# A change to a kernel

A Trainium2 kernel in raw Bass. Each change is traced through the code before it is run; then its result is given, and at the end why.

## The inputs

From the reference program:

~~~python
D_MODEL = 1024
BATCH = 1
SEQ = 512
DEPTH = 2
GRID_W = 64
CTX_LEN = 256
BLK = 128
ROPE_BASE = 10000.0
NORM_EPS = 1e-6
A_HEADS = 8
A_KV_HEADS = 2
A_HD = 64
A_WINDOW = 128
B_HEADS = 4
B_HD = 128
B_CHUNK = 128
B_FORGET_BIAS = 3.0
C_HEADS = 4
C_Q_LORA = 512
C_KV_LORA = 256
C_NOPE = 128
C_ROPE = 64
C_VD = 128
D_HEADS = 4
D_HD = 64
D_VD = 2 * D_HD
N_BRANCH = 4
BRANCH_W = 512
FFN_HIDDEN = ((8 * D_MODEL + 3 * 256 - 1) // (3 * 256)) * 256
IN_SPLITS = (A_HEADS * A_HD, A_KV_HEADS * A_HD, A_KV_HEADS * A_HD,
             B_HEADS * B_HD, B_HEADS * B_HD, B_HEADS * B_HD, 4 * B_HEADS, B_HEADS * B_HD,
             C_Q_LORA, C_KV_LORA, C_ROPE,
             D_HEADS * 2 * D_HD, D_HEADS * 2 * D_HD, D_HEADS * D_VD,
             N_BRANCH * D_MODEL)
IN_OFFSETS = tuple(int(o) for o in np.cumsum(IN_SPLITS)[:-1])
D_IN = sum(IN_SPLITS)
kernel_name = 'hybrid_gated_parallel_mixer_dit'
_drawn_inputs = setup_inputs
def setup_inputs(seed: int = 0) -> dict:
    key = jax.random.key(seed)
    ks = iter(jax.random.split(key, 32))
    f32 = jnp.float32
    def nrm(shape, scale):
        return jax.random.normal(next(ks), shape, f32) * scale
    def gain(shape):
        return 1.0 + nrm(shape, 0.05)
    L = DEPTH
    forget_offset = jnp.repeat(jnp.array([0.0, B_FORGET_BIAS, 0.0, B_FORGET_BIAS], f32), B_HEADS)
    return {
        'x': nrm((BATCH, SEQ, D_MODEL), 1.0),
        'c': nrm((BATCH, D_MODEL), 1.0),
        'ctx': nrm((BATCH, CTX_LEN, D_MODEL), 1.0),
        'c_ctx': nrm((D_MODEL,), 1.0),
        'w_mod': nrm((L, D_MODEL, 6 * D_MODEL), 0.5 * D_MODEL ** -0.5),
        'b_mod': nrm((L, 6 * D_MODEL), 0.01),
        'g_mix_pre': gain((L, D_MODEL)),
        'g_mix_post': gain((L, D_MODEL)),
        'g_ffn_pre': gain((L, D_MODEL)),
        'g_ffn_post': gain((L, D_MODEL)),
        'w_in': nrm((L, D_MODEL, D_IN), D_MODEL ** -0.5),
        'a_sink': nrm((L, A_HEADS), 1.0),
        'b_gate_bias': nrm((L, 4 * B_HEADS), 0.1) + forget_offset,
        'c_g_q': gain((L, C_Q_LORA)),
        'c_g_kv': gain((L, C_KV_LORA)),
        'c_w_uq': nrm((L, C_Q_LORA, C_HEADS * (C_NOPE + C_ROPE)), C_Q_LORA ** -0.5),
        'c_w_uk': nrm((L, C_KV_LORA, C_HEADS * C_NOPE), C_KV_LORA ** -0.5),
        'c_w_uv': nrm((L, C_KV_LORA, C_HEADS * C_VD), C_KV_LORA ** -0.5),
        'd_lam_q1': nrm((L, D_HD), 0.1),
        'd_lam_k1': nrm((L, D_HD), 0.1),
        'd_lam_q2': nrm((L, D_HD), 0.1),
        'd_lam_k2': nrm((L, D_HD), 0.1),
        'd_g_sub': gain((L, D_VD)),
        'w_branch': nrm((L, N_BRANCH, BRANCH_W, D_MODEL), BRANCH_W ** -0.5),
        'w_out': nrm((L, D_MODEL, D_MODEL), D_MODEL ** -0.5),
        'w_gate_up': nrm((L, D_MODEL, 2 * FFN_HIDDEN), D_MODEL ** -0.5),
        'w_down': nrm((L, FFN_HIDDEN, D_MODEL), FFN_HIDDEN ** -0.5),
    }
def setup_inputs(seed=0):
    import zlib
    import numpy as np
    out = dict(_drawn_inputs(seed))
    spreads = {}
    factors = {'a_sink': 200.0,
     'c_g_q': 8.0,
     'c_g_kv': 8.0,
     'd_lam_q1': 5.803,
     'd_lam_k1': 200.0,
     'd_lam_q2': 30.207,
     'd_g_sub': 16.793}
    for name, (base, spread) in spreads.items():
        noise = np.random.default_rng([zlib.crc32(name.encode()), seed]).standard_normal(out[name].shape)
        drawn = base * np.exp(spread * noise) if base else spread * noise
        out[name] = jnp.asarray(drawn.astype(out[name].dtype))
    for name, factor in factors.items():
        out[name] = (out[name] * factor).astype(out[name].dtype)
    return out
~~~

## The kernel

This version passes the check below. Parts that the changes do not touch are left out, as marked.

~~~python
# ... lines 1 to 4 stand in the diff
ALU = mybir.AluOpType
ACT = mybir.ActivationFunctionType
AX = mybir.AxisListType.X
F32 = mybir.dt.float32
F32R = mybir.dt.float32r
BF16 = mybir.dt.bfloat16
P = 128
D_MODEL, SEQ, CTX_LEN, DEPTH, GRID_W, ROPE_BASE = 1024, 512, 256, 2, 64, 10000.0
TOK = CTX_LEN + SEQ
NT = TOK // P
CT = CTX_LEN // P
KD = D_MODEL // P
EPS = 1e-6
A_HEADS, A_HD, A_GROUP = 8, 64, 4
HEADS = 4
HD = 128
C_NOPE, C_ROPE = 128, 64
# ... lines 22 to 24 left out
BW = 512
# ... lines 26 to 28 left out
COL, _at = {}, 0
for _name, _width in SPLITS.items():
    COL[_name] = _at
# ... lines 32 to 38 left out
UNIT = 2048
WT = TOK
# ... lines 41 to 43 left out
class Group:
    def __init__(self, layer, name, n, nt, kc, lat, x, kind, dst=None):
        self.layer, self.name, self.n, self.nt, self.kc, self.lat = layer, name, n, nt, kc, lat
        self.x, self.kind, self.dst = x, kind, dst
        self.last = self.early = False
# ... lines 49 to 55 stand in the diff
    def __init__(self, layer, first, end, per, b0, tile):
        self.layer, self.first, self.end, self.per, self.b0, self.tile = layer, first, end, per, b0, tile
# ... lines 58 to 61 left out
def plan():
    phases = [("setup", 0, None), ("load_x", 0, None), ("mod", 0, None)]
    for l in range(DEPTH):
        q = l == DEPTH - 1
        gemm = lambda *groups: phases.append(("gemm", l, list(groups)))
        phases.append(("norm_mix", l, None))
        gemm(Group(l, "misc", 1, 2, KD, False, "u", "copy", [31, 26]),
# ... lines 69 to 81 stand in the diff
        attend_and_merge("a", 0)
        gemm(Group(l, "c_kv", 1, 2, KD, False, "u", "copy", 12), Group(l, "c_q", 2, 2, KD, q, "u", "copy", 8))
        phases.append(("norm_c", l, None))
# ... lines 85 to 101 left out
    last = None
# ... lines 103 to 106 left out
            tile += g.n * g.nt * (g.halves if g.kind == "fill" else 1)
# ... lines 108 to 110 left out
    last.last = True
    for before, (kind, _, groups) in zip(phases, phases[1:]):
        if before[0] in ("norm_mix", "norm_ffn", "split_merged"):
# ... lines 114 to 116 left out
    for at, name, l, first, end, tile in ((0, "misc", 0, 8, 15, 4), (0, "d_q", 0, 15, 21, 20), (0, "w_out", 0, 21, 24, 24),
                                          (0, "up0", 1, 0, 11, 0), (1, "misc", 1, 11, 18, 4), (1, "d_q", 1, 18, 24, 20)):
# ... lines 119 to 121 left out
def pairs(eng, g, body, peel=False):
    whole = g.n // 2
    first = whole if g.name in SQUARED else 1 if peel or g.early else 0
    end = whole - (1 if g.last and g.n % 2 == 0 else 0)
    for it in range(first if end - first > 1 else 0):
# ... lines 127 to 132 left out
    else:
# ... lines 134 to 139 stand in the diff
    return 12 if l == DEPTH - 1 else (12, 12, 24)[i % 3]
def fill_done(l, kind, i):
    return sum(fill_quota(l, kind, j) for j in range(i + 1)) // (3 * KD)
# ... lines 143 to 147 left out
def mlstm_steps(l):
    back = list(range(CT))[::-1] + list(range(CT, NT))[::-1]
    seen, out = set(), []
    for f, b in zip(range(NT), back):
        for d, c in ((0, f), (1, b)):
            want = c >= CT or l < DEPTH - 1
            out.append((d, c, want, c not in seen))
            if want:
                seen.add(c)
    return out
def build(nc, x, c, ctx_in, c_ctx, w_mod, b_mod, g_mix_pre, g_mix_post, g_ffn_pre, g_ffn_post, w_in, a_sink,
          b_gate_bias, c_g_q, c_g_kv, c_w_uq, c_w_uk, c_w_uv, d_lam_q1, d_lam_k1, d_lam_q2, d_lam_k2, d_g_sub,
          w_branch, w_out, w_gate_up, w_down, rope_cos, rope_sin, out):
    phases, n_units, background = plan()
    stack = ExitStack()
    with stack:
        def sb(name, shape, dt=F32):
            return stack.enter_context(nc.sbuf_tensor(name, shape, dt))
        def sem(name):
            return stack.enter_context(nc.semaphore(name))
        ident, ones = sb("ident", [P, P]), sb("ones", [P, P])
# ... lines 169 to 186 left out
        gates = sb("gates", [P, NT, 16])
# ... lines 188 to 196 left out
        b_ws, b_den = sb("b_ws", [P, HEADS]), sb("b_den", [P, HEADS])
        u_hi, u_lo = sb("u_hi", [P, KD, WT], F32R), sb("u_lo", [P, KD, WT], F32R)
        u_base = nc.sbuf_base - 2 * KD * WT * 4
        w_raw = [sb(f"w_raw{i}", [P, UNIT]) for i in range(2)]
        w_hi = [sb(f"w_hi{i}", [P, UNIT], F32R) for i in range(2)]
        w_lo = [sb(f"w_lo{i}", [P, UNIT], F32R) for i in range(2)]
        NX = 33
        space = sb("space", [P, NX, WT])
# ... lines 205 to 208 left out
        def words(tile, n):
            return space[:, tile:tile + (n + WT - 1) // WT, :].rearrange("p a b -> p (a b)")[:, 0:n]
# ... lines 211 to 221 left out
        def back_part(bk, slot):
            return words(bk.tile, 2 * UNIT + 1024)[:, 2 * UNIT + slot * 512:2 * UNIT + slot * 512 + 512].rearrange(
                "p (s n) -> p s n", s=2)
        vec_rows = space[:, 29, WT - DEPTH * P:WT].rearrange("p (l n) -> p l n", l=DEPTH)
# ... lines 226 to 232 stand in the diff
        b_wts, b_kws = (B_TMP[:, i * BW:(i + 1) * BW].rearrange("p (h n) -> p h n", h=HEADS) for i in range(2))
        b_t1, b_num = (B_TMP[:, 2 * BW + i * 516:2 * BW + (i + 1) * 516].rearrange("p (h n) -> p h n", h=HEADS)
                       for i in range(2))
        v_tok = words(20, NT * BW).rearrange("p (t n) -> p t n", t=NT)
        av_tok = words(17, NT * P).rearrange("p (t n) -> p t n", t=NT)
        y_tok = {k: [space[:, i, 0:BW] for i in (30, 24 if k == "a" else 31)] for k in "acd"}
# ... lines 239 to 244 stand in the diff
        vectors_in, scalars_in, bcast_in = sem("vectors_in"), sem("scalars_in"), sem("bcast_in")
# ... lines 246 to 249 left out
        w_landed = [sem(f"w_landed{i}") for i in range(2)]
        w_hi_done, w_lo_done = sem("w_hi_done"), sem("w_lo_done")
        acc_ready = sem("acc_ready")
        acc_free = [sem("acc_free0"), sem("acc_free1")]
# ... lines 254 to 262 left out
        h_loaded, h_stored, x_loaded = sem("h_loaded"), sem("h_stored"), [sem(f"x_loaded{t}") for t in range(NT)]
# ... lines 264 to 269 left out
        pt_ready, pt_copied, pv_ready, y_copied = (sem("pt_ready"), sem("pt_copied"), sem("pv_ready"),
# ... lines 271 to 276 stand in the diff
        m_wqk, m_wt, m_wts, m_kws = sem("m_wqk"), sem("m_wt"), sem("m_wts"), sem("m_kws")
# ... lines 278 to 295 left out
                self.eng.wait_ge(phase_end, 4 * self.n)
# ... lines 297 to 302 stand in the diff
            return ps[:, 2 * slot, 0:SEQ] if lat else ps[:, 2 * slot:2 * slot + 2, 0:TOK // 2]
# ... lines 304 to 309 left out
        def dst_tile(g, it, s, j):
            if isinstance(g.dst, list):
                return g.dst[j]
            return g.dst + g.nt * s + j + 2 * g.nt * it
        class Counts:
# ... lines 315 to 321 stand in the diff
            if kind == "norm_mix":
# ... lines 323 to 418 left out
        def _(sp):
# ... lines 420 to 430 left out
            def load_unit(g, it, s):
# ... lines 432 to 465 left out
                elif name.startswith("uq"):
                    width, first = (C_NOPE, 0) if name == "uq_nope" else (C_ROPE, C_NOPE)
# ... lines 468 to 482 left out
                elif name.startswith("down"):
                    half = int(name[4:])
                    src = w_down[l, half * HALF * P:(half + 1) * HALF * P].rearrange("(k p) n -> p k n", p=P)
                    quarters(raw[:, 0:HALF * P].rearrange("p (k n) -> p k n", k=HALF), src[:, :, cols(0, P, P)])
# ... lines 487 to 493 stand in the diff
            tokens = [ctx_in[0, t * P:(t + 1) * P, :] for t in range(CT)] + \
                     [x[0, t * P:(t + 1) * P, :] for t in range(SEQ // P)]
            for t in range(NT):
                sp.dma_start(x_tok[:, t, :], tokens[t]).then_inc(x_loaded[t], 16)
            load_vectors(sp, 1)
            sp.wait_ge(vectors_in, 16 * 10 * DEPTH)
# ... lines 500 to 506 left out
            for index, phase in enumerate(phases):
                groups = groups_of(phase)
# ... lines 509 to 530 left out
        def _(pe):
# ... lines 532 to 586 left out
            def gemm(groups, bk):
                for g in groups:
                    if g.name == "branch1":
                        pe.wait_ge(y_split, HEADS * (n.ysp + 1))
                        n.ysp += 1
                    pairs(pe, g, lambda it, s: gemm_unit(g, it, s, bk, g.u0 - groups[0].u0), peel=bk is not None)
                if bk is not None:
                    for i in bk.rest(sum(g.n for g in groups) - 1):
                        back_unit(bk, 0, i)
# ... lines 596 to 611 left out
            def transposes(blocks):
                for src, t in blocks:
                    if n.tr >= 2:
                        pe.wait_ge(tr_copied, n.tr - 1)
                    for i, tile in enumerate(src):
                        last = nc.tensor.transpose(ps[:, 4 + n.tr % 2, i * P:(i + 1) * P],
# ... lines 618 to 624 stand in the diff
                    wv = [w[:, 0:g.kc * g.nt * P].rearrange("p (k n) -> p k n", k=g.kc)
                          for w in (w_hi[slot], w_lo[slot])]
                    pe.wait_ge(w_lo_done, g.u0 + v + 1)
# ... lines 628 to 638 stand in the diff
                                        last.then_inc(acc_ready, 1)
                                    yield
            def attend(l, kind, g):
# ... lines 642 to 648 stand in the diff
                        if n.map >= 2:
                            pe.wait_ge(probs_ready, n.map - 1)
                        b0 = 2 * (n.map % 2)
                        for at, a, b in runs:
                            bank, col = b0 + at // 512, at % 512
                            here = [m for m in masks if at <= m[0] < at + b - a]
                            for pi, (lhs, rhs) in enumerate(prods):
                                last = nc.tensor.matmul(ps[:, bank, col:col + b - a], lhs, rhs(a, b), start=pi == 0,
                                                        stop=pi == len(prods) - 1 and not here)
                            for mi, (mat, d) in enumerate(here):
                                mc = mat % 512
                                last = nc.tensor.matmul(ps[:, bank, mc:mc + P], ident_b[:, :], mask_b[:, d, :],
                                                        start=False, stop=mi == len(here) - 1)
                        last.then_inc(scores_ready, 1)
                        n.map += 1
                def probs_t(i):
                    _, keys = job_maps(l, kind, *jobs[i])
# ... lines 666 to 674 left out
                    first = (len(keys) + 1) // 2
# ... lines 676 to 717 left out
                tile_t(len(jobs) - 1)
# ... lines 719 to 726 stand in the diff
                    if i:
# ... lines 728 to 734 stand in the diff
                        for h in range(HEADS):
# ... lines 736 to 760 stand in the diff
                            pe.wait_ge(m_num, w)
                        for h in range(HEADS):
                            at = (h % 2) * (HD + 1)
# ... lines 764 to 767 left out
                        for h in range(HEADS):
                            at = (h % 2) * (HD + 1)
                            last = nc.tensor.matmul(ps[:, 6 + h // 2, at:at + HD + 1], space[:, 12 + h, cs],
# ... lines 771 to 776 stand in the diff
                    pe.wait_ge(m_kws, i + 1)
                    for h in range(HEADS):
                        at = (h % 2) * (HD + 1)
# ... lines 780 to 784 left out
            for index, (kind, l, arg) in enumerate(phases):
                if kind == "gemm":
                    gemm(arg, background.get(index))
                elif kind == "mod":
                    pe.wait_ge(vectors_in, 16 * 10 * DEPTH)
                    for ll in range(DEPTH):
                        nc.tensor.transpose(ps[:, ll, 0:N_ROWS], vec_rows[0:N_ROWS, ll, :],
                                            ident[0:N_ROWS, 0:N_ROWS]).then_inc(tr_ready, 1)
# ... lines 793 to 825 left out
                elif kind.startswith("prep_"):
                    if kind != "prep_b":
                        transposes(v_blocks(kind, l))
                    else:
# ... lines 830 to 833 left out
                                             lf[:, d].rearrange("p t h -> p (t h)"), start=True, stop=True)
# ... lines 835 to 841 stand in the diff
                            pe.wait_ge(tr_copied, n.tr - 1)
# ... lines 843 to 861 left out
        def _(act):
            ph, n, own = Phases(act), Counts(), Order(act, act_step)
            A = nc.scalar.activation
            def split(g, it, s):
                slot, u = (g.u0 + s + 1) % 2, g.u0 + s + 2 * it + 1
                if isinstance(u, int) and u >= n_units:
                    return
                act.wait_ge(w_landed[slot], 64 * ((g.u0 + s + 1) // 2 + 1) + 64 * it)
                if not (isinstance(u, int) and u < 2):
# ... lines 871 to 878 stand in the diff
                if g.name == "w_out" and 2 * it + s == 2:
                    act.dma_start(space[:, 0:8, :], h_dram[:, :, :]).then_inc(h_loaded, 16)
                    n.h_in += 1
                for j in range(g.nt):
                    t = g.t0 + g.nt * s + j
                    if g.kind == "swiglu":
                        if j == 0:
                            act.wait_ge(acc_ready, t + 1 + g.nt * 2 * it)
# ... lines 887 to 889 left out
                            A(tile_at(30 + s, g.lat), acc(t % 2, g.lat), ACT.Silu).then_inc(gate_silu, 1)
                            act.wait_ge(gate_silu, hid + 1)
                            act.sem_inc(acc_free[t % 2], 1)
                    elif g.kind in ("copy", "sigmoid"):
                        act.wait_ge(acc_ready, t + 1 + g.nt * 2 * it)
                        if g.name in SQUARED:
                            square(g.nt * (2 * it + s) + j, MIX_SCR, g.lat, acc(t % 2, g.lat), tile_at)
                        A(tile_at(dst_tile(g, it, s, j), g.lat), acc(t % 2, g.lat),
                          ACT.Copy if g.kind == "copy" else ACT.Sigmoid).then_inc(acc_free[t % 2], 1)
# ... lines 899 to 903 left out
            def gemm(l, groups):
                if groups[-1].name == "branch1":
                    for h in range(HEADS):
                        A(y_hi[:, h, toks(groups[0].lat)], space[:, 16 + h, toks(groups[0].lat)],
                          ACT.Copy).then_inc(y_hi_done, 1)
                elif groups[-1].kind == "merge":
                    tok = toks(groups[-1].lat)
                    act.dma_start(space[:, 20:28, tok], m_dram[:, :, tok]).then_inc(m_loaded, 16)
                kind = ROPES_OF.get(groups[0].name)
                if kind is not None:
                    cos, sin, _, _ = rope_space(kind)
                    act.dma_start(cos, rope_cos).then_inc(rope_in, 16)
                    act.dma_start(sin, rope_sin).then_inc(rope_in, 16)
                    n.rope += len(rope_list(kind, l))
                for g in groups:
                    pairs(act, g, lambda it, s: gemm_unit(g, it, s), peel=g.kind == "swiglu")
                g = groups[-1]
                if g.kind == "merge" and g.dst[0] != 3:
                    if g.dst[0] == 1:
                        act.wait_ge(branch_gated, g.m0 + KD)
                    else:
                        n.added += KD
                        act.wait_ge(branch_added, n.added)
                    act.dma_start(m_dram[:, :, toks(g.lat)], space[:, 0:8, toks(g.lat)]).then_inc(m_stored, 16)
                    n.parked += 1
                elif g.kind == "merge":
                    n.added += KD
# ... lines 931 to 971 left out
            def attend(l, kind, g):
# ... lines 973 to 976 left out
                def fill_split(i):
                    v, at = i // span, i % span
                    u = g.u0 + v + 1
                    slot = u % 2
                    if at == 0:
                        act.wait_ge(w_landed[slot], 64 * (u // 2 + 1))
                        act.wait_ge(acc_ready, g.t0 + chunks * v)
                    if at < 2:
                        part = slice(at * (UNIT // 2), (at + 1) * (UNIT // 2))
                        last = A(w_hi[slot][:, part], w_raw[slot][:, part], ACT.Copy)
                    if at == 1:
                        last.then_inc(w_hi_done, 1)
                def fill_evict(c):
                    t = g.t0 + c
                    act.wait_ge(acc_ready, t + 1)
                    if c == 0:
                        act.wait_ge(m_stored, 16 * n.parked)
                    tile, cols = c // g.halves, fill_cols(g, c % g.halves)
                    A(space[:, tile, cols], ps[:, FILL_BANK, 0:cols.stop - cols.start],
                      ACT.Copy).then_inc(acc_free[t % 2], 1)
# ... lines 997 to 1020 left out
                def yt_copy():
                    act.wait_ge(yt_ready, n.yt + 1)
                    t = yt_tiles[n.yt - yt0]
                    dst = y_hi[:, :, t * P:(t + 1) * P]
                    src = ps[:, 4, :].rearrange("p (h n) -> p h n", h=4)
                    if kind == "d":
                        A(dst, src, ACT.Copy, scale=g_sub[:, l:l + 1]).then_inc(yt_hi, 1)
                    else:
                        A(dst, src, ACT.Copy).then_inc(yt_hi, 1)
# ... lines 1030 to 1032 left out
                evicted = 0
                exps(0)
                for i in range(len(jobs)):
# ... lines 1036 to 1043 left out
                    pt_copy(i)
                    if i + 1 < len(jobs):
# ... lines 1046 to 1053 stand in the diff
                        act.wait_ge(m_dm, n.lstm_e + 1)
                        A(b_w[i % 2], b_dm[i % 2], ACT.Exp).then_inc(m_w, 1)
                        n.lstm_e += 1
# ... lines 1057 to 1069 stand in the diff
            for index, (kind, l, arg) in enumerate(phases):
                if kind == "gemm":
                    gemm(l, arg)
                elif kind == "setup":
                    load_vectors(act, 0)
                    act.wait_ge(w_landed[0], 64)
                    A(w_hi[0][:, :], w_raw[0][:, :], ACT.Copy).then_inc(w_hi_done, 1)
                elif kind == "mod":
                    act.wait_ge(tr_ready, n.tr + DEPTH)
                    for ll in range(DEPTH):
                        A(vec[:, ll, :], ps[:, ll, 0:N_ROWS], ACT.Copy).then_inc(tr_copied, 1)
# ... lines 1081 to 1112 left out
                elif kind.startswith("prep_"):
                    blocks = v_blocks(kind, l)
                    for i, (srcs, t) in enumerate(blocks):
                        act.wait_ge(tr_ready, n.tr + 1)
                        bank = ps[:, 4 + n.tr % 2, :]
                        if kind == "prep_b" and len(srcs) == 4:
                            A(vaug[:, t, :, 0:HD], bank.rearrange("p (h n) -> p h n", h=HEADS),
                              ACT.Copy).then_inc(tr_copied, 1)
                        elif kind == "prep_b":
                            A(gates[:, t, :], bank[:, 0:16], ACT.Copy).then_inc(tr_copied, 1)
                        elif kind == "prep_a":
                            A(av_tok[:, t, :], bank[:, 0:P], ACT.Copy).then_inc(tr_copied, 1)
                        else:
                            A(v_tok[:, t, :], bank, ACT.Copy).then_inc(tr_copied, 1)
                        n.tr += 1
                    if kind == "prep_b":
                        act.wait_ge(lf_abs, DEPTH + l + 1)
                        own.did(A(ls[:, :, :, :], ls[:, :, :, :], ACT.Exp, scale=-1.0))
                        own.wait()
                        A(ls[:, :, :, :], ls[:, :, :, :], ACT.Ln, bias=1.0).then_inc(lf_log, 1)
                        act.wait_ge(rope_done, n.rope)
                        act.dma_start(space[0:64, 32, :], space[64:P, 32, :]).then_inc(dup_in, 16)
# ... lines 1135 to 1143 stand in the diff
                    for k in range(KD):
                        A(u_hi[:, k, toks(l == DEPTH - 1)], space[:, k, toks(l == DEPTH - 1)],
                          ACT.Copy).then_inc(split_hi, 1)
                    split(phases[index + 1][2][0], 0, 0)
                elif kind == "store":
                    for t in range(SEQ // P):
                        act.wait_ge(tr_copied, n.tr + 2 * (t + 1))
                        act.dma_start(out[0, t * P:(t + 1) * P, :], space[:, 16 + 2 * t:18 + 2 * t, :].rearrange(
                            "p a b -> p (a b)")[:, 0:D_MODEL]).then_inc(out_stored, 16)
                ph.end()
        @block.vector
        def _(dve):
            ph, n, own = Phases(dve), Counts(), Order(dve, dve_step)
            V = nc.vector
            def split(g, it, s):
                slot, u = (g.u0 + s + 1) % 2, g.u0 + s + 2 * it + 1
                if isinstance(u, int) and u >= n_units:
                    return
                dve.wait_ge(w_hi_done, u + 1)
                V.tensor_tensor(w_lo[slot][:, :], w_raw[slot][:, :], w_hi[slot][:, :].bitcast(F32),
                                ALU.subtract).then_inc(w_lo_done, 1)
            def gemm_unit(g, it, s, bk, at):
# ... lines 1166 to 1171 left out
                for j in range(g.nt):
                    t = g.t0 + g.nt * s + j
                    if g.kind == "swiglu" and j == 1:
                        dve.wait_ge(acc_ready, t + 1 + g.nt * 2 * it)
# ... lines 1176 to 1180 left out
                        dve.sem_inc(acc_free[t % 2], 1)
                    elif g.kind == "add":
                        dve.wait_ge(acc_ready, t + 1 + g.nt * 2 * it)
                        dst = tile_at(dst_tile(g, it, s, j), g.lat)
                        V.tensor_tensor(dst, dst, acc(t % 2, g.lat), ALU.add).then_inc(acc_free[t % 2], 1)
                    elif g.kind == "merge":
                        i, _ = g.dst
                        tile = g.nt * (2 * it + s) + j
                        dve.wait_ge(acc_ready, t + 1)
# ... lines 1190 to 1202 stand in the diff
            def scalars():
                dve.wait_ge(bcast_in, 16 * 6 * DEPTH)
# ... lines 1205 to 1223 left out
            def back_sums(bk, it, i):
                q = bk.b0 + i + 2 * bk.per * it
                slot = (bk.b0 + i) % 2
# ... lines 1227 to 1334 left out
            def attend(l, kind, g):
# ... lines 1336 to 1342 left out
                def fill_split(i):
                    v, at = i // span, i % span - 2
                    u = g.u0 + v + 1
                    slot = u % 2
                    if at == 0:
                        dve.wait_ge(w_hi_done, u + 1)
                    if 0 <= at < parts:
                        part = slice(at * (UNIT // parts), (at + 1) * (UNIT // parts))
                        last = V.tensor_tensor(w_lo[slot][:, part], w_raw[slot][:, part],
                                               w_hi[slot][:, part].bitcast(F32), ALU.subtract)
                    if at == parts - 1:
                        last.then_inc(w_lo_done, 1)
# ... lines 1355 to 1475 left out
                finish(len(jobs) - 1)
# ... lines 1477 to 1483 stand in the diff
                own.did(V.memset(m_st[:, :, :], 0.0))
                own.did(V.memset(vaug[:, :, :, HD:HD + 1], 1.0))
                own.wait()
                steps = mlstm_steps(l)
                def diagonal(k):
                    d, ch, _, _ = steps[k]
                    V.tensor_tensor(b_diag[(n.lstm + k) % 2], ident[:, :].unsqueeze(1).to_broadcast([P, HEADS, P]),
                                    bc(r_in[:, d, ch, :], P), ALU.mult).then_inc(m_diag, 1)
                def maxima(k):
                    d, ch, want, _ = steps[k]
                    i, r, m = n.lstm + k, r_in[:, d, ch, :], m_st[:, d, :]
                    dm, arg = b_dm[i % 2], b_arg[:, i % 2]
# ... lines 1496 to 1520 left out
                for k, (d, ch, want, first) in enumerate(steps):
# ... lines 1522 to 1525 left out
                    if want:
                        dve.wait_ge(m_w, w + 1)
                        dve.wait_ge(m_scores, w + 1)
                        V.scalar_tensor_tensor(weights, ps[:, 1, :], HD ** -0.5, weights, ALU.mult,
                                               ALU.mult).then_inc(m_wqk, 1)
                    dve.wait_ge(m_ex, i + 1)
# ... lines 1532 to 1541 stand in the diff
                            return ps[:, b:b + 2, 0:2 * (HD + 1)].rearrange("p b (h n) -> p b h n", h=2)
                        def four(ap):
# ... lines 1544 to 1569 left out
            for index, (kind, l, arg) in enumerate(phases):
# ... lines 1571 to 1624 left out
                elif kind.startswith("prep_"):
                    n.tr += len(v_blocks(kind, l))
                    if kind == "prep_b":
# ... lines 1628 to 1644 left out
                        own.wait()
                        for d in range(2):
# ... lines 1647 to 1654 stand in the diff
                                        ps[:, 4 + n.tr % 2, :].rearrange("p (k n) -> p k n", k=4),
                                        ALU.mult).then_inc(tr_copied, 1)
# ... lines 1657 to 1659 left out
                elif kind == "split_merged":
                    tok = toks(l == DEPTH - 1)
                    for k in range(KD):
                        n.hi += 1
                        dve.wait_ge(split_hi, n.hi)
                        V.tensor_tensor(u_lo[:, k, tok], space[:, k, tok], u_hi[:, k, tok].bitcast(F32),
                                        ALU.subtract).then_inc(u_ready, 1)
# ... lines 1667 to 1676 left out
        def _(pool):
            ph, n, own = Phases(pool), Counts(), Order(pool, pool_step)
            G = nc.gpsimd
            def gemm(groups):
                if groups[-1].name == "branch1":
                    tok = toks(groups[0].lat)
# ... lines 1683 to 1739 left out
            def mlstm(l):
                steps = mlstm_steps(l)
                def bc(ap, width):
                    return ap.unsqueeze(2).to_broadcast([P, HEADS, width])
                for k, (d, ch, want, first) in enumerate(steps):
                    if want:
                        pool.wait_ge(m_den, n.lstm_w + 1)
                        h_out = hacc[:, ch, :].rearrange("p (h n) -> p h n", h=HEADS)
                        if first:
                            G.tensor_tensor(h_out, b_num[:, :, 0:HD], bc(b_den[:, :], HD), ALU.mult).then_inc(m_h, 1)
                        else:
                            own.did(G.tensor_tensor(b_num[:, :, 0:HD], b_num[:, :, 0:HD], bc(b_den[:, :], HD),
                                                    ALU.mult))
                            own.wait()
                            G.tensor_tensor(h_out, h_out, b_num[:, :, 0:HD], ALU.add).then_inc(m_h, 1)
                        n.lstm_w += 1
                n.lstm += len(steps)
# ... lines 1757 to 1815 left out
~~~

## The check

Each version is built for the chip and then run in the instruction-level simulator with its race detector on. The run must end, and the outputs must be finite and agree with the reference within bounds. A version can fail by a data race, a semaphore race, a deadlock, NaN or inf, wrong values, a read of memory that it has not written, or a refusal by the build. The simulator fills memory that was never written with NaN and refuses most reads of bytes that still belong to an earlier tile.

## Change 1, to the kernel above

~~~diff
--- before.py
+++ after.py
@@ -1,4 +1,5 @@
 from contextlib import ExitStack
+from itertools import chain
 import numpy as np
 import concourse.bass as bass
 from concourse import mybir
@@ -49,7 +50,8 @@
         self.halves = 1 if lat else 2
 def groups_of(phase):
     kind, _, arg = phase
-    return arg if kind == "gemm" else [arg[1]] if kind == "attend" else []
+    return arg if kind in ("gemm", "mlstm") else [arg[1]] if kind == "attend" else []
+PARKED1 = 6
 SQUARED = ("w_out", "down1")
 PE_MOD = 4
 class Background:
@@ -69,13 +71,14 @@
              Group(l, "b_q", 2, 2, KD, q, "u", "copy", 12),
              Group(l, "b_k", 2, 2, KD, False, "u", "copy", 16),
              Group(l, "b_v", 2, 2, KD, False, "u", "copy", 0))
-        phases += [("prep_b", l, None), ("mlstm", l, None)]
-        gemm(Group(l, "b_o", 2, 2, KD, q, "u", "sigmoid", 0))
+        phases.append(("prep_b", l, None))
+        phases.append(("mlstm", l, [Group(l, "b_o", 2, 2, KD, q, "u", "fill", 0),
+                                    Group(l, "gates1", PARKED1 // 2, 2, KD, q, "u", "fill", None)]))
         phases.append(("gate_b", l, None))
         def attend_and_merge(kind, i):
             phases.append(("attend", l, (kind, Group(l, f"gates{i}", 4, 2, KD, q, "u", "fill", 0))))
             gemm(Group(l, f"branch{i}", 2, 4, HEADS, q, "y", "merge", (i, 0)))
-        gemm(Group(l, "gates1", 4, 2, KD, q, "u", "sigmoid", 20),
+        gemm(Group(l, "gates1_rest", (KD - PARKED1) // 2, 2, KD, q, "u", "sigmoid", 20 + PARKED1),
              Group(l, "branch1", 2, 4, HEADS, q, "y", "merge", (1, 0)))
         gemm(Group(l, "a_q", 2, 2, KD, q, "u", "copy", 12), Group(l, "a_v", 1, 1, KD, False, "u", "copy", 16))
         phases.append(("prep_a", l, None))
@@ -134,6 +137,11 @@
         end = 0
     for i in range(2 * end, g.n):
         body(i // 2, i % 2)
+def mlstm_chunks(l):
+    return [1, 1, 1, 1, 0, 1, 1, 1, 1, 0, 1, 1] if l == DEPTH - 1 else [2, 2, 1] * 4
+def mlstm_split_steps(l):
+    counts, per = mlstm_chunks(l), 2 * (1 if l == DEPTH - 1 else 2)
+    return [next(k for k in range(2 * NT) if sum(counts[:k + 1]) > per * v) for v in range(2 + PARKED1 // 2)]
 def fill_quota(l, kind, i):
     if kind == "a":
         return 6 if l == DEPTH - 1 else 8
@@ -226,7 +234,7 @@
         x_tok = nc.alloc_sbuf_tensor_at("x_tok", [P, NT, D_MODEL], F32, offset=u_base + KD * WT * 4)
         vaug = words(20, NT * HEADS * (HD + 1)).rearrange("p (t h n) -> p t h n", t=NT, h=HEADS)
         hacc = words(4, NT * BW).rearrange("p (t n) -> p t n", t=NT)
-        c_st = words(0, 2 * HEADS * (HD + 1)).rearrange("p (d h n) -> p d h n", d=2, h=HEADS)
+        c_st = words(29, 2 * HEADS * (HD + 1)).rearrange("p (d h n) -> p d h n", d=2, h=HEADS)
         B_TWO = words(8, 6 * BW).rearrange("p (r s h n) -> p r s h n", r=3, s=2, h=HEADS)
         b_diag, b_dm, b_w = ([B_TWO[:, i, j] for j in range(2)] for i in range(3))
         B_TMP = words(26, 2 * BW + 2 * HEADS * (HD + 1))
@@ -239,6 +247,8 @@
         pt_buf = [space[:, 28 + i, :] for i in range(2)]
         p_buf = [space[:, 24 + i, :] for i in range(4)]
         ps = stack.enter_context(nc.psum_tensor("ps", [P, 8, 512], F32))
+        gate_stage = [space[:, 25, 0:SEQ], space[:, 24, WT - SEQ:WT]]
+        g_dram = nc.dram_tensor("g_scratch", [P, PARKED1, WT], F32, kind="Internal").ap()
         h_dram = nc.dram_tensor("h_scratch", [P, KD, WT], F32, kind="Internal").ap()
         m_dram = nc.dram_tensor("m_scratch", [P, KD, WT], F32, kind="Internal").ap()
         phase_end = sem("phase_end")
@@ -271,6 +281,7 @@
                                                    sem("y_copied"))
         yt_ready, yt_hi, yt_copied = sem("yt_ready"), sem("yt_hi"), sem("yt_copied")
         rms_in, rms_out = sem("rms_in"), sem("rms_out")
+        g_stored, g_loaded, o_sig = sem("g_stored"), sem("g_loaded"), sem("o_sig")
         m_stored, m_loaded, gate_sig = sem("m_stored"), sem("m_loaded"), sem("gate_sig")
         m_diag, m_rows, m_scores, m_keys = sem("m_diag"), sem("m_rows"), sem("m_scores"), sem("m_keys")
         m_dm, m_w, m_arg, m_ex = sem("m_dm"), sem("m_w"), sem("m_arg"), sem("m_ex")
@@ -297,6 +308,7 @@
         def toks(lat):
             return LAT if lat else ALL
         FILL_BANK = 7
+        M_FILL_BANK = 2
         def fill_cols(g, half):
             return LAT if g.lat else slice(half * (TOK // 2), (half + 1) * (TOK // 2))
         def acc(slot, lat):
@@ -315,7 +327,7 @@
             def __init__(self):
                 self.sq = self.chunk = self.mean = self.tr = self.rope = self.ropes_in = self.dup = 0
                 self.h_in = self.h_out = self.job = self.map = self.yt = self.lstm = self.ysp = self.rms = self.hi = self.low = 0
-                self.parked = self.added = self.sig = 0
+                self.parked = self.added = self.sig = self.staged = self.opened = 0
         MIX_SCR, FFN_SCR = (16, 17, 18, 19, 20), (30, 31, 32, 19, 20)
         def norm_spec(kind, l):
             q = l == DEPTH - 1
@@ -487,7 +499,8 @@
                 elif name == "w_out":
                     quarters(r8, w_out[l].rearrange("(k p) n -> p k n", p=P)[:, :, cols(0, 256, 256)])
                 else:
-                    first = COL["gates"] + D_MODEL * int(name[5:]) if name.startswith("gates") else COL[name]
+                    first = COL["gates"] + D_MODEL * int(name[5]) if name.startswith("gates") else COL[name]
+                    first += PARKED1 * P if name == "gates1_rest" else 0
                     quarters(r8, win[:, :, cols(first, 256, 256)])
             groups_in_order = [g for phase in phases for g in groups_of(phase)]
             load_unit(groups_in_order[0], 0, 0)
@@ -618,7 +631,7 @@
                                                    space[:, tile, t * P:(t + 1) * P], ident[:, :])
                     last.then_inc(tr_ready, 1)
                     n.tr += 1
-            def fill_products(g):
+            def fill_products(g, fill_bank):
                 x_hi, x_lo = X[g.x]
                 for v in range(g.n):
                     slot = (g.u0 + v) % 2
@@ -628,11 +641,12 @@
                     for j in range(g.nt):
                         for half in range(g.halves):
                             before = g.t0 + (g.nt * v + j) * g.halves + half - 1
-                            pe.wait_ge(acc_free[before % 2], before // 2 + 1)
+                            if before >= 0:
+                                pe.wait_ge(acc_free[before % 2], before // 2 + 1)
                             cols = fill_cols(g, half)
                             for k in range(g.kc):
                                 for m, (w, xx) in enumerate(((0, x_hi), (0, x_lo), (1, x_hi))):
-                                    last = nc.tensor.matmul(ps[:, FILL_BANK, 0:cols.stop - cols.start],
+                                    last = nc.tensor.matmul(ps[:, fill_bank, 0:cols.stop - cols.start],
                                                             wv[w][:, k, j * P:(j + 1) * P], xx[:, k, cols],
                                                             start=k == 0 and m == 0, stop=k == g.kc - 1 and m == 2)
                                     if k == g.kc - 1 and m == 2:
@@ -642,7 +656,7 @@
                 jobs = attend_jobs(l, kind)
                 heads = A_HEADS if kind == "a" else HEADS
                 dv = 64 if kind == "a" else HD
-                products = fill_products(g)
+                products = fill_products(g, FILL_BANK)
                 def scores(i):
                     maps, _ = job_maps(l, kind, *jobs[i])
                     for prods, runs, masks in maps:
@@ -719,8 +733,12 @@
                 if kind == "d":
                     n_mixed[0] += len(jobs)
             n_mixed = [0]
-            def mlstm(l):
-                steps = mlstm_steps(l)
+            def mlstm(l, groups):
+                steps, counts = mlstm_steps(l), mlstm_chunks(l)
+                fills = chain(*(fill_products(g, M_FILL_BANK) for g in groups))
+                def fill(k, place):
+                    for _ in range({0: (0, 0, 0), 1: (12, 8, 4), 2: (24, 14, 10)}[counts[k]][place]):
+                        next(fills)
                 def rows(k):
                     i = n.lstm + k
                     pe.wait_ge(m_diag, i + 1)
@@ -728,7 +746,7 @@
                         pe.wait_ge(m_arg, i)
                     nc.tensor.matmul(ps[:, 0, :], ones[:, :], b_diag[i % 2].rearrange("p h n -> p (h n)"), start=True,
                                      stop=True).then_inc(m_rows, 1)
-                def products(k):
+                def scores(k):
                     _, ch, want, _ = steps[k]
                     cs = slice(ch * P, (ch + 1) * P)
                     if want:
@@ -736,25 +754,33 @@
                             last = nc.tensor.matmul(ps[:, 1, h * P:(h + 1) * P], space[:, 12 + h, cs],
                                                     space[:, 16 + h, cs], start=True, stop=True)
                         last.then_inc(m_scores, 1)
+                def keys(k):
+                    _, ch, _, _ = steps[k]
+                    cs = slice(ch * P, (ch + 1) * P)
                     if n.lstm + k:
                         pe.wait_ge(m_kws, n.lstm + k)
                     for h in range(HEADS):
-                        last = nc.tensor.transpose(ps[:, 2, h * P:(h + 1) * P], space[:, 16 + h, cs], ident[:, :])
+                        last = nc.tensor.transpose(ps[:, 3, h * P:(h + 1) * P], space[:, 16 + h, cs], ident[:, :])
                     last.then_inc(m_keys, 1)
                 rows(0)
-                products(0)
+                scores(0)
+                keys(0)
                 for k, (d, ch, want, _) in enumerate(steps):
                     i, w = n.lstm + k, n.lstm_w
                     cs = slice(ch * P, (ch + 1) * P)
-                    if k + 1 < len(steps):
+                    more = k + 1 < len(steps)
+                    if more:
                         rows(k + 1)
+                    fill(k, 0)
                     if want:
                         pe.wait_ge(m_wqk, w + 1)
+                        pe.wait_ge(m_kws, i + 1)
                         for h in range(HEADS):
                             last = nc.tensor.transpose(ps[:, 3, h * P:(h + 1) * P], b_w[i % 2][:, h, :], ident[:, :])
                         last.then_inc(m_wt, 1)
-                    if k + 1 < len(steps):
-                        products(k + 1)
+                    if more:
+                        scores(k + 1)
+                    fill(k, 1)
                     if want:
                         pe.wait_ge(m_wts, w + 1)
                         if w:
@@ -771,6 +797,10 @@
                                                     c_st[:, d, h, :], start=True, stop=True)
                         last.then_inc(m_prod, 1)
                         n.lstm_w += 1
+                    if more:
+                        keys(k + 1)
+                    fill(k, 2)
+                    if want:
                         pe.wait_ge(m_num, n.lstm_w)
                     elif i:
                         pe.wait_ge(m_state, i)
@@ -835,7 +865,7 @@
                         nc.tensor.matmul(ps[:, 1, 0:48], ones[:, :], lf[:, :].rearrange("p d t h -> p (d t h)"),
                                          start=True, stop=True).then_inc(cum_ready, 1)
                 elif kind == "mlstm":
-                    mlstm(l)
+                    mlstm(l, arg)
                 elif kind == "gate_b":
                     for t in range(CT if l == DEPTH - 1 else 0, NT):
                         if n.tr >= 2:
@@ -871,8 +901,13 @@
                     act.wait_ge(acc_ready, g.t0 + g.nt * s + 2 * g.nt * it)
                 A(w_hi[slot][:, :], w_raw[slot][:, :], ACT.Copy).then_inc(w_hi_done, 1)
             def gemm_unit(g, it, s):
+                l = g.layer
                 if not (g.early and isinstance(it, int) and 2 * it + s == 0):
                     split(g, it, s)
+                if g.name == "gates1_rest" and 2 * it + s == 0:
+                    act.wait_ge(g_loaded, 16 * (l + 1))
+                    for tile in range(20, 20 + PARKED1):
+                        A(space[:, tile, toks(g.lat)], space[:, tile, toks(g.lat)], ACT.Sigmoid).then_inc(gate_sig, 1)
                 if g.kind == "merge" and g.dst[0] != 1 and 2 * it + s == 0:
                     for tile in range(KD):
                         A(space[:, tile, toks(g.lat)], space[:, tile, toks(g.lat)], ACT.Sigmoid).then_inc(gate_sig, 1)
@@ -1046,8 +1081,30 @@
                         exps(i + 1, slice(1, 2))
                 fill_evict(evicted)
                 yt_copy()
-            def mlstm(l):
-                steps = mlstm_steps(l)
+            def mlstm(l, groups):
+                steps, counts, at_steps = mlstm_steps(l), mlstm_chunks(l), mlstm_split_steps(l)
+                u0, t0, halves = groups[0].u0, groups[0].t0, groups[0].halves
+                def fill_split(k):
+                    for v in (v for v, first in enumerate(at_steps) if first == k):
+                        u = u0 + v + 1
+                        act.wait_ge(w_landed[u % 2], 64 * (u // 2 + 1))
+                        act.wait_ge(acc_ready, t0 + 2 * halves * v)
+                        A(w_hi[u % 2][:, :], w_raw[u % 2][:, :], ACT.Copy).then_inc(w_hi_done, 1)
+                def fill_evict(c):
+                    t, tile = t0 + c, c // halves
+                    cols = fill_cols(groups[0], c % halves)
+                    src = ps[:, M_FILL_BANK, 0:cols.stop - cols.start]
+                    act.wait_ge(acc_ready, t + 1)
+                    if tile < HEADS:
+                        A(space[:, tile, cols], src, ACT.Copy).then_inc(acc_free[t % 2], 1)
+                        return
+                    if c >= HEADS * halves + 2:
+                        act.wait_ge(g_stored, 16 * (n.staged - 1))
+                    dst = gate_stage[n.staged % 2][:, 0:cols.stop - cols.start]
+                    A(dst, src, ACT.Copy).then_inc(acc_free[t % 2], 1)
+                    act.wait_ge(acc_free[t % 2], t // 2 + 1)
+                    act.dma_start(g_dram[:, tile - HEADS, cols], dst).then_inc(g_stored, 16)
+                    n.staged += 1
                 def exps(k):
                     i = n.lstm + k
                     if steps[k][2]:
@@ -1057,13 +1114,26 @@
                     act.wait_ge(m_arg, i + 1)
                     A(b_ex[:, i % 2], b_arg[:, i % 2], ACT.Exp).then_inc(m_ex, 1)
                 exps(0)
+                evicted = 0
                 for k, (_, _, want, _) in enumerate(steps):
+                    if counts[k] == 2:
+                        fill_evict(evicted)
+                        evicted += 1
                     if want:
                         act.wait_ge(m_wt, n.lstm_w + 1)
                         A(b_wts, ps[:, 3, :].rearrange("p (h n) -> p h n", h=HEADS), ACT.Copy).then_inc(m_wts, 1)
                         n.lstm_w += 1
                     if k + 1 < len(steps):
                         exps(k + 1)
+                    fill_split(k)
+                    if counts[k]:
+                        fill_evict(evicted)
+                        evicted += 1
+                for tile in range(HEADS):
+                    act.wait_ge(acc_free[0], (t0 + 1 + HEADS * halves) // 2)
+                    act.wait_ge(acc_free[1], (t0 + HEADS * halves) // 2)
+                    A(space[:, tile, toks(groups[0].lat)], space[:, tile, toks(groups[0].lat)],
+                      ACT.Sigmoid).then_inc(o_sig, 1)
                 n.lstm += len(steps)
             n.lstm_e = 0
             n.lstm_w = 0
@@ -1135,9 +1205,12 @@
                         n.dup += 1
                         act.wait_ge(dup_in, 16 * n.dup)
                 elif kind == "mlstm":
-                    mlstm(l)
+                    mlstm(l, arg)
                 elif kind == "gate_b":
                     n.tr += NT - (CT if l == DEPTH - 1 else 0)
+                    tok = toks(l == DEPTH - 1)
+                    act.wait_ge(g_stored, 16 * n.staged)
+                    act.dma_start(space[:, 20:20 + PARKED1, tok], g_dram[:, :, tok]).then_inc(g_loaded, 16)
                 elif kind == "attend":
                     attend(l, *arg)
                 elif kind == "split_merged":
@@ -1190,13 +1263,13 @@
                         if i == 1:
                             dve.wait_ge(acc_free[0], (g.t0 + 1) // 2)
                             dve.wait_ge(acc_free[1], g.t0 // 2)
-                        else:
+                        if i != 1 or tile < PARKED1:
                             dve.wait_ge(gate_sig, n.sig + tile + 1)
                         gate = 20 + tile if i == 1 else tile
                         V.tensor_tensor(tile_at(tile, g.lat), tile_at(gate, g.lat), acc(t % 2, g.lat),
                                         ALU.mult).then_inc(branch_gated, 1)
-                        if i != 1 and tile == KD - 1:
-                            n.sig += KD
+                        if tile == KD - 1:
+                            n.sig += PARKED1 if i == 1 else KD
                         m = g.m0 + tile
                         dve.wait_ge(branch_gated, m + 1)
                         dve.sem_inc(acc_free[t % 2], 1)
@@ -1477,7 +1550,14 @@
                 yt_low(len(yt_tiles) - 1)
                 n.job += len(jobs)
                 n.yt += len(yt_tiles)
-            def mlstm(l):
+            def mlstm(l, groups):
+                at_steps = mlstm_split_steps(l)
+                def fill_split(k):
+                    for v in (v for v, first in enumerate(at_steps) if first + 1 == k):
+                        u = groups[0].u0 + v + 1
+                        dve.wait_ge(w_hi_done, u + 1)
+                        V.tensor_tensor(w_lo[u % 2][:, :], w_raw[u % 2][:, :], w_hi[u % 2][:, :].bitcast(F32),
+                                        ALU.subtract).then_inc(w_lo_done, 1)
                 def bc(ap, width):
                     return ap.unsqueeze(2).to_broadcast([P, HEADS, width])
                 own.did(V.memset(c_st, 0.0))
@@ -1532,10 +1612,11 @@
                     own.did(V.tensor_scalar(b_ws[:, :], ex[:, 2, :], HD ** -0.5, None, ALU.mult))
                     own.wait()
                     dve.wait_ge(m_keys, i + 1)
-                    V.tensor_tensor(b_kws, ps[:, 2, :].rearrange("p (h n) -> p h n", h=HEADS), bc(b_ws[:, :], P),
+                    V.tensor_tensor(b_kws, ps[:, 3, :].rearrange("p (h n) -> p h n", h=HEADS), bc(b_ws[:, :], P),
                                     ALU.mult).then_inc(m_kws, 1)
                     if k + 1 < len(steps):
                         maxima(k + 1)
+                    fill_split(k)
                     if want:
                         dve.wait_ge(m_prod, w + 1)
                         def banks(b):
@@ -1647,8 +1728,9 @@
                             own.did(V.tensor_tensor(r_in[:, d], gate_i[:, d], bcum[:, d], ALU.subtract))
                         own.wait()
                 elif kind == "mlstm":
-                    mlstm(l)
+                    mlstm(l, arg)
                 elif kind == "gate_b":
+                    dve.wait_ge(o_sig, HEADS * (l + 1))
                     for t in range(CT if l == DEPTH - 1 else 0, NT):
                         dve.wait_ge(tr_ready, n.tr + 1)
                         V.tensor_tensor(space[:, 16:20, t * P:(t + 1) * P], space[:, 0:4, t * P:(t + 1) * P],
~~~

### Trace

1. The diff in order.
- `chain` import.
- `groups_of` returns the mlstm list; `PARKED1 = 6`.
- Plan: b_o (n=2) and gates1 (n=3) become fills inside mlstm, and `gates1_rest` (n=1) goes to tiles 26, 27.
- New `mlstm_chunks` and `mlstm_split_steps`.
- `c_st` moves to tile 29.
- New `gate_stage`, DRAM `g_scratch`, and semaphores g_stored, g_loaded, o_sig. `M_FILL_BANK = 2`.
- Weight column for gates1_rest.
- PE: fills interleaved, key transposes moved to bank 3 and issued later, m_kws wait before the weight transposes.
- ACT: splits, evictions, parking DMAs, sigmoids, reload.
- DVE: `gate_sig` waits, fill_split, bank 3 read, o_sig wait.

2. Chunk counts. Layer 0 has halves=2: (2+3) units × 2 tiles × 2 = 20 chunks, and `[2, 2, 1] * 4` sums to 20. Layer 1 has 10 chunks and its list sums to 10. One chunk is 8×3 = 24 matmuls: 12+8+4 = 24 and 24+14+10 = 48. The generators are drained exactly.

3. Split steps. Layer 0 gives [0,2,4,7,9]; layer 1 gives [0,2,5,7,10]. ACT splits unit u0+v+1 at the end of that step and DVE one step later: 1,3,5,8,10 and 1,3,6,8,11. All are within steps 0..11. PE needs unit 1 at step 2, unit 2 at step 4, unit 3 at step 7: each is split before. Does ACT's `acc_ready, t0 + 2 * halves * v` wait on something PE reaches only later? Layer 0, v=2, k=4 needs 8 chunks; 7 are done before, and place 0 of step 4 issues all 24 matmuls of the eighth. v=4, k=9 needs 16; 15 are done before, with the same relief. No cycle.

4. Deadlock in one step. With count 2, PE's place 0 finishes a chunk; ACT evicts it at the top of the step, so `acc_free[before % 2]` opens for place 1. PE then waits m_wqk and m_kws; DVE's kws needs m_keys from `keys(k)`, issued in step k-1, and m_ex, from exps(k), also of step k-1. DVE's fill_split waits w_hi_done, which ACT signals before its last evict of step k-1. The order holds. Lines 1522 to 1525 and the SP loader's loop are left out.

5. Bank 3 is shared by keys and weight transposes. Keys(k) is read by DVE, ended by m_kws i+1, which PE now awaits before writing the `b_w` transposes. ACT's copy ends with m_wts, awaited before `keys(k + 1)`; that also waits m_kws n.lstm+k+1. For an unwanted step no weight transpose exists. Bank 2 is written only by fills, each after the previous chunk's acc_free. The PSUM rule by bank is kept.

6. SBUF. c_st: 1032 words, tile 29 and 264 words of tile 30. vec_rows in tile 29 is read in the mod phase only, among the printed lines. B_TMP is 2056 words from tile 26, ending in tile 28. vaug is 3096 words, tiles 20 to 23 plus 24 words of tile 24; stage 1 starts at word 256 there. Stage 0 is in tile 25, which B_TMP does not reach. Fills of b_o land in tiles 0 to 3, which c_st has left; hacc starts at 4. No overlap.

7. o_sig and gate_sig. ACT waits acc_free[0] ≥ (t0+1+8)//2 and acc_free[1] ≥ (t0+8)//2, which are the even and odd counts below t0+8, then signs 4 per layer; DVE waits 4(l+1). gate_sig gets 6 for branch1 and 8 for each other branch; n.sig advances by the same. Tiles 26 and 27 are covered by the acc_free pair of waits. Columns: name[5] is '1', plus 768 for the rest.

8. Parking DMAs. ACT issues
`act.dma_start(g_dram[:, tile - HEADS, cols], dst).then_inc(g_stored, 16)` and reuses a buffer after
`if c >= HEADS * halves + 2: act.wait_ge(g_stored, 16 * (n.staged - 1))`.
Layer 0: c=8 stages DMA 0 from tile 25, c=9 DMA 1 from tile 24, neither with a wait. At c=10, n.staged=2, the wait is for 16, meant as "DMA 0 has finished reading tile 25". Are DMA 0 and DMA 1 ordered on this one semaphore? Nothing waits between their issues: c=9 waits only on acc_ready and its own acc_free.

9. Both can be in flight, and both add to g_stored through up to 16 engines' increments. The Trainium skill's DMA page says completion is not FIFO per issuing engine, and that two DMAs in flight sharing one semaphore can satisfy an intermediate wait with the later one's increments; it asks for one semaphore per slot. So 16 can be met by part of DMA 0 and part of DMA 1, and ACT may then overwrite tile 25 while DMA 0 still reads it. At c=11 the wait is 32 with DMAs 0, 1 and 2 issued, and the same holds; the last in layer 0, c=19, waits 16×10 with 11 issued. Layer 1 begins with 12 staged, all awaited in gate_b; c=6 has n.staged=14 and waits 208 with DMAs 12 and 13 open.

10. Could spacing close it? A chunk lies between stores, usually longer than a DMA, but that is timing rather than an order. Other streams printed here keep separate semaphores per slot (`w_landed` list, `x_loaded` per tile) or wait for the whole total.

11. The reload. `g_stored, 16 * n.staged` asks for the full total, 192 then 288, so it is sound. The load to tiles 20 to 25 follows vaug's last reads in the previous phase, taking the phase waits as barriers; ACT waits g_loaded 16(l+1), and that also precedes layer 1's writes of g_scratch.

12. Weighing. Fill order, banks, space and gate counts close. The one fault found is g_stored: a partial wait on a semaphore shared by two unordered DMAs, open in both layers and first at c=10 of layer 0. A detector should report it as a wait that different increments can meet; the overwrite of the stage buffer is its consequence. If the detector treats one queue's stores as ordered, the version would pass. The forecast is a semaphore race.

Verdict before the run: it fails with a semaphore race (chance of passing: 30 in 100).

### Result

The version failed with a semaphore race.

~~~text
SemaphoreRace: Activation (I-17029) waits for semaphore $176 g_stored >= 16, which can be met by Activation (I-17016) (incremented it to 16) and also by Activation (I-17026) (incremented it to 32): on hardware the wait may pass after either.
~~~

## Trying a fix

Steps 8 and 9 found this fault. In the message, g_stored >= 16 is the wait at c=10 in layer 0; the increment to 16 comes from one open store and that to 32 from the other. Each stage buffer needs its own count, and the reload needs both.

~~~diff
--- before.py
+++ after.py
@@ -282,5 +282,6 @@
         yt_ready, yt_hi, yt_copied = sem("yt_ready"), sem("yt_hi"), sem("yt_copied")
         rms_in, rms_out = sem("rms_in"), sem("rms_out")
-        g_stored, g_loaded, o_sig = sem("g_stored"), sem("g_loaded"), sem("o_sig")
+        g_stored = [sem(f"g_stored{i}") for i in range(2)]
+        g_loaded, o_sig = sem("g_loaded"), sem("o_sig")
         m_stored, m_loaded, gate_sig = sem("m_stored"), sem("m_loaded"), sem("gate_sig")
         m_diag, m_rows, m_scores, m_keys = sem("m_diag"), sem("m_rows"), sem("m_scores"), sem("m_keys")
@@ -1100,9 +1101,9 @@
                         return
                     if c >= HEADS * halves + 2:
-                        act.wait_ge(g_stored, 16 * (n.staged - 1))
+                        act.wait_ge(g_stored[n.staged % 2], 16 * (n.staged // 2))
                     dst = gate_stage[n.staged % 2][:, 0:cols.stop - cols.start]
                     A(dst, src, ACT.Copy).then_inc(acc_free[t % 2], 1)
                     act.wait_ge(acc_free[t % 2], t // 2 + 1)
-                    act.dma_start(g_dram[:, tile - HEADS, cols], dst).then_inc(g_stored, 16)
+                    act.dma_start(g_dram[:, tile - HEADS, cols], dst).then_inc(g_stored[n.staged % 2], 16)
                     n.staged += 1
                 def exps(k):
@@ -1210,5 +1211,6 @@
                     n.tr += NT - (CT if l == DEPTH - 1 else 0)
                     tok = toks(l == DEPTH - 1)
-                    act.wait_ge(g_stored, 16 * n.staged)
+                    act.wait_ge(g_stored[0], 16 * ((n.staged + 1) // 2))
+                    act.wait_ge(g_stored[1], 16 * (n.staged // 2))
                     act.dma_start(space[:, 20:20 + PARKED1, tok], g_dram[:, :, tok]).then_inc(g_loaded, 16)
                 elif kind == "attend":
~~~

Each slot now has one store open at a time: reuse waits for all n.staged // 2 earlier stores of its parity before the next is issued. The reload waits for 96 on both semaphores, then 144 on both, matching 12 and 18 stores. One semaphore is added. Parking and fill order are unchanged. The remaining risk is a later fault that the first hid, likely a tile overlap or a wait in left-out lines; passing is the likelier outcome. Chance of passing: 80 in 100.

The patched version passed the check.

The run confirms that a semaphore per slot removes the race, and no second fault showed; the patched version was not run on a chip. The patch cures the fault: each wait asks for all that was issued on its slot, so the two stores can still be in flight together and nothing of the change is given up. The tile overlap or wait in left-out lines that the forecast named as a risk was a guess, and did not appear.

## Why change 1 failed

The deciding rule is on the Trainium skill's DMA page: DMAs in flight together do not complete in a fixed order, and an intermediate count on a shared semaphore does not tell which one landed, so each in-flight slot needs its own. Before the change `gates1` was an ordinary gemm into tiles from 20, with no stage buffer and no store. On a chip the failing version could overwrite `gate_stage[0]` while store 0 still reads it, by that page's rule; not run.

The trace in hindsight. Steps 8 and 9 decided it, and what they say of `g_stored` holds. The recount agrees elsewhere: 20 and 10 chunks, split steps [0,2,4,7,9] and [0,2,5,7,10], 160 with 11 issued, 208 in layer 1, totals 192 and 288. Two steps are loose without changing the forecast. Step 7's 8 is layer 0's `HEADS * halves`; in layer 1 it is 4, so those waits cover the counts below t0+4. Step 8's "Nothing waits between their issues" holds for `g_stored` only, since ACT also waits on `m_wt`, `m_dm` and `m_arg` there; none of these orders the two stores. Step 12's doubt is settled: the detector does not take these two stores' increments of `g_stored` as ordered, though both are issued on one queue. The patched version keeps the fill order, banks, tiles and gate counts of steps 2 to 7, so the check found no fault there. Step 5's "Bank 2 is written only by fills" and step 4's loader order rested partly on left-out lines; step 11 took the phase waits as barriers.

To carry over. When a change lets more than one DMA be in flight, check whether a wait asks for less than everything issued on a semaphore that several open DMAs increment; give each slot its own semaphore, or wait for the full total.
